# A change to a kernel

A Trainium2 kernel in Tile. Each change is traced through the code before it is run; then its result is given, and at the end why.

## The inputs

From the reference program:

~~~python
D_MODEL = 2048
BATCH = 1
SEQ = 256
DEPTH = 2
N_MIXERS = 2
N_ATTN = (DEPTH + 1) // 2
N_HGRN = DEPTH // 2
ATTN_HEAD_DIM = 64
ATTN_HEADS = D_MODEL // ATTN_HEAD_DIM
ATTN_KV_HEADS = ATTN_HEADS // 8
ATTN_GROUP = ATTN_HEADS // ATTN_KV_HEADS
WINDOW = 128
BLOCK = 128
ATTN_Q_DIM = ATTN_HEADS * ATTN_HEAD_DIM
ATTN_KV_DIM = ATTN_KV_HEADS * ATTN_HEAD_DIM
ATTN_IN_DIM = ATTN_Q_DIM + 2 * ATTN_KV_DIM
ATTN_SCALE = 1.0 / math.sqrt(ATTN_HEAD_DIM)
HGRN_EXPAND = 128
HGRN_HEADS = D_MODEL // HGRN_EXPAND
HGRN_DK = HGRN_EXPAND
HGRN_DV = D_MODEL // HGRN_HEADS
HGRN_FDIM = HGRN_HEADS * HGRN_DK
HGRN_IDIM = HGRN_HEADS * HGRN_DV
HGRN_IN_DIM = 2 * HGRN_FDIM + 2 * HGRN_IDIM
HGRN_SCALE = 1.0 / math.sqrt(HGRN_DK)
CHUNK = 64
D_FF = 4 * D_MODEL
N_MOD = 6
EPS = 1e-6
kernel_name = "hybrid_swa_hgrn2_block"
_first_inputs = setup_inputs
_narrow_inputs = setup_inputs
~~~

The reference program's inputs, by name, type and shape:

~~~text
x: float32 [1, 256, 2048]
c: float32 [1, 2048]
mod_w: float32 [2, 2048, 12288]
mod_b: float32 [2, 12288]
norm_mix: float32 [2, 2048]
norm_mlp: float32 [2, 2048]
attn_w_in: float32 [1, 2048, 2560]
attn_w_out: float32 [1, 2048, 2048]
attn_q_gain: float32 [1, 64]
attn_k_gain: float32 [1, 64]
attn_sinks: float32 [1, 32]
hgrn_w_in: float32 [1, 2048, 8192]
hgrn_w_out: float32 [1, 2048, 2048]
hgrn_o_gain: float32 [1, 16, 128]
hgrn_lb_logits: float32 [2, 2048]
mlp_w1: float32 [2, 2048, 8192]
mlp_w2: float32 [2, 8192, 2048]
~~~

## The kernel

This version passes the check below. Parts that the changes do not touch are left out, as marked.

~~~python
from contextlib import ExitStack
import concourse.bass as bass
import concourse.tile as tile
from concourse import mybir
from concourse._compat import with_exitstack
F32 = mybir.dt.float32
F32R = mybir.dt.float32r
I32 = mybir.dt.int32
AF = mybir.ActivationFunctionType
ALU = mybir.AluOpType
AX = mybir.AxisListType
P = 128
T = 256
D = 2048
KB = 16
F = 8192
NCHUNK = F // D
EPS = 1e-6
HEADS = 32
HD = 64
NQ = 16
# ... lines 22 to 27 stand in the diff
NB = 4
NW = 5
@with_exitstack
def trunk(ctx, tc, a, out):
    nc = tc.nc
    pe, dve, act, sp, pool_q = nc.tensor, nc.vector, nc.scalar, nc.sync, nc.gpsimd
    const = ctx.enter_context(tc.tile_pool(name="const", bufs=1))
    wpool = ctx.enter_context(tc.tile_pool(name="wpool", bufs=NW))
# ... lines 36 to 76 stand in the diff
    dve.tensor_tensor(out=om, in0=l0, in1=l1, op=ALU.max)
    dve.tensor_tensor(out=l0, in0=l0, in1=om, op=ALU.subtract)
    dve.tensor_tensor(out=l1, in0=l1, in1=om, op=ALU.subtract)
    act.activation(out=lbl, in_=lbl, func=AF.Exp)
    dve.tensor_tensor(out=om, in0=l0, in1=l1, op=ALU.add)
# ... lines 82 to 84 left out
    dve.tensor_tensor(out=lb, in0=l0, in1=l1, op=ALU.add)
    dve.tensor_tensor(out=lb, in0=lb, in1=l0, op=ALU.subtract)
    dve.tensor_scalar(out=om, in0=lb, scalar1=-1.0, scalar2=1.0, op0=ALU.mult, op1=ALU.add)
    def rsqrt(v, y, t, b):
        dve.tensor_scalar(out=y.bitcast(I32), in0=v.bitcast(I32), scalar1=-0.5,
                          scalar2=float(0x5F3759DF), op0=ALU.mult, op1=ALU.add)
        dve.tensor_scalar(out=b, in0=v, scalar1=-0.5, scalar2=None, op0=ALU.mult)
        for _ in range(3):
            dve.tensor_tensor(out=t, in0=y, in1=y, op=ALU.mult)
            dve.tensor_tensor(out=t, in0=t, in1=b, op=ALU.mult)
            dve.scalar_tensor_tensor(out=y, in0=t, scalar=1.5, in1=y, op0=ALU.add, op1=ALU.mult)
    seq = []
    wpos = []
    def put(items, mod_items=(), per=None):
        mod_items = list(mod_items)
        n = len(items)
        done = 0
        for i, it in enumerate(items):
            want = -(-len(mod_items) * (i + 1) // n) if per is None else min(len(mod_items), per(i))
            while done < want:
                seq.append(mod_items[done])
                done += 1
            wpos.append(len(seq))
            seq.append(("w", len(wpos) - 1, it))
        seq.extend(mod_items[done:])
    def mods_of(l, which, k0=0, n=KB):
# ... lines 111 to 124 stand in the diff
        if c > 0:
            rest += [a["mlp1a"][(c - 1) * 16 + n] for n in range(16)]
        rest += [a["mlp2"][0, n * NCHUNK + c] for n in range(16)]
    put(rest, mods_of(0, G2) + two(1, SC1, SH1, 0, KB) + mods_of(1, G1))
    put([a["hin"][i] for i in range(64)], (two(1, SC2, SH2, 0, KB))[:26])
    put([a["hout"][n] for n in range(16)], (two(1, SC2, SH2, 0, KB))[26:], per=lambda i: i + 1)
    rest = []
    for c in range(NCHUNK):
        rest += [a["mlp1b"][c * 16 + n] for n in range(16)]
        rest += [a["mlp2"][1, n * NCHUNK + c] for n in range(16)]
    put(rest, mods_of(1, G2), per=lambda i: i // 4 + 1)
# ... lines 136 to 148 stand in the diff
        e = seq[p]
        r = raws.pop(p)
        if e[0] == "m":
# ... lines 152 to 157 stand in the diff
                part = r[:, i * (D // 2):(i + 1) * (D // 2)]
                wh = wpool.tile([P, D // 2], F32R, tag="wh", name="wh")
                wl = wpool.tile([P, D // 2], F32R, tag="wl", name="wl")
                act.copy(out=wh, in_=part)
# ... lines 162 to 172 stand in the diff
            prep_one()
    bg = []
    bgst = {"slot": 0, "n": 0}
    def later(delay, fn):
        bg.append((bgst["slot"] + delay, bgst["n"], fn))
        bgst["n"] += 1
        bg.sort(key=lambda e: (e[0], e[1]))
    def hook():
        bgst["slot"] += 1
        while bg and bg[0][0] <= bgst["slot"]:
            bg.pop(0)[2]()
    def flush():
        while bg:
            hook()
    def mmtile():
        return psum.tile([P, 2 * T], F32, tag="mm", name="mm", bufs=3)
    def wtile(key, kb):
        wh, wl = W[key][kb // KH]
        c = slice((kb % KH) * P, (kb % KH + 1) * P)
        return wh[:, c], wl[:, c]
    def mm_std(op, evac, count=1):
        keys = list(range(st["w"], st["w"] + count))
        ahead(count - 1)
        pss = [mmtile() for _ in keys]
        for kb in range(KB):
            while op[kb] is None:
                hook()
            for i, key in enumerate(keys):
# ... lines 201 to 204 left out
                if (kb * count + i) % 4 == 3:
                    hook()
        for i, key in enumerate(keys):
            evac(pss[i])
            W.pop(key)
        st["w"] += count
        ahead(LAG - 1)
    def three(ps, wh, wl, o, first, last):
        pe.matmul(ps, lhsT=wh, rhs=o[:, :T], start=first, stop=False)
        pe.matmul(ps, lhsT=wh, rhs=o[:, T:2 * T], start=False, stop=False)
        pe.matmul(ps, lhsT=wl, rhs=o[:, :T], start=False, stop=last)
    def mm_u(op, evac):
        key = st["w"]
        ahead(0)
        ps = mmtile()
        for kb in range(KB):
# ... lines 221 to 225 left out
            if kb % 4 == 3:
                hook()
        sc = tmp.tile([P, 1], F32, tag="swc", name="swc", bufs=4)
        dve.tensor_reduce(out=sc, in_=ps[:, T:T + 2], axis=AX.X, op=ALU.add)
        evac(ps[:, :T], sc)
        W.pop(key)
        st["w"] += 1
        ahead(LAG - 1)
    def mm_half(op, half, evac):
        key = st["w"]
        ahead(0)
        ps = mmtile()
        for u in range(2):
            wh, wl = W[key][u]
            for k in range(KH):
                three(ps[:, u * T:(u + 1) * T], wh[:, k * P:(k + 1) * P], wl[:, k * P:(k + 1) * P],
                      op[half * KH + k], k == 0, k == KH - 1)
                if k % 4 == 3:
                    hook()
        evac(ps)
        W.pop(key)
        st["w"] += 1
        ahead(LAG - 1)
    def mm_v(op, half, ps, first, last):
        key = st["w"]
        ahead(0)
        for k in range(KH):
            wh, wl = W[key][k // 4]
            c = slice((k % 4) * T, (k % 4 + 1) * T)
            o = op[half * KH + k]
            for b in range(2):
                f = first and k == 0 and b == 0
                hs = slice(b * P, (b + 1) * P)
# ... lines 259 to 268 left out
    def wt(cols=T, name="w"):
        return tmp.tile([P, cols], F32, tag="w", name=name, bufs=3)
    def total(ps, out_t):
        t = wt()
        act.copy(out=t, in_=ps[:, T:])
        dve.tensor_tensor(out=out_t, in0=ps[:, :T], in1=t, op=ALU.add)
    def hilo(opt, src_t):
        act.copy(out=opt[:, :T], in_=src_t)
        dve.tensor_tensor(out=opt[:, T:2 * T], in0=src_t, in1=opt[:, :T].bitcast(F32), op=ALU.subtract)
    nstate = {}
    def norm_add(kb):
        sq = wt()
# ... lines 281 to 288 left out
    def norm_rstd():
        ss = psum.tile([P, 2], F32, tag="sm", name="sst", bufs=1)
        for b in range(2):
            pe.matmul(ss[:, b:b + 1], lhsT=nstate["sc"][:, b * P:(b + 1) * P], rhs=quad,
                      start=True, stop=True)
        sm = tmp.tile([P, 8], F32, tag="nsm", name="nsm")
        dve.tensor_scalar(out=sm[:, 0:2], in0=ss, scalar1=1.0 / D, scalar2=EPS,
                          op0=ALU.mult, op1=ALU.add)
        rsqrt(sm[:, 0:2], sm[:, 2:4], sm[:, 4:6], sm[:, 6:8])
        dg = tmp.tile([P, T], F32, tag="dg", name="dg", bufs=1)
        for b in range(2):
            dve.tensor_scalar(out=dg[:, b * P:(b + 1) * P], in0=ident, scalar1=sm[:, 2 + b:3 + b],
                              scalar2=None, op0=ALU.mult)
        nstate["dg"] = dg
    def norm_bcast():
        rb = psum.tile([P, T], F32, tag="sm", name="rb", bufs=1)
        pe.matmul(rb, lhsT=ones, rhs=nstate["dg"], start=True, stop=True)
        rbs = tmp.tile([P, T], F32, tag="rbs", name="rbs", bufs=1)
        act.copy(out=rbs, in_=rb)
        return rbs
# ... lines 309 to 311 left out
    gsc = const.tile([P, 4, KB], F32, tag="gsc", name="gsc")
    def mod_bias(l, which, k0=0, n=KB):
        s = mods[:, l, which * 16 + k0: which * 16 + k0 + n]
        dve.tensor_tensor(out=s, in0=s, in1=modb[:, l, which * 16 + k0: which * 16 + k0 + n],
                          op=ALU.add)
    def mod_prep(l, half, k0=0, n=KB):
        sh, sc = (SH1, SC1) if half == 0 else (SH2, SC2)
        mod_bias(l, sh, k0, n)
        mod_bias(l, sc, k0, n)
        g = l * 2 + half
        dve.scalar_tensor_tensor(out=gsc[:, g, k0:k0 + n],
                                 in0=mods[:, l, sc * 16 + k0: sc * 16 + k0 + n], scalar=1.0,
                                 in1=gains[:, g, k0:k0 + n], op0=ALU.add, op1=ALU.mult)
    def make_h(l, half, rbs, kb, s):
        sh = SH1 if half == 0 else SH2
        g = l * 2 + half
        t = tmp.tile([P, T], F32, tag="ht", name="ht", bufs=2)
        dve.scalar_tensor_tensor(out=t, in0=X[kb], scalar=gsc[:, g, kb:kb + 1], in1=rbs,
                                 op0=ALU.mult, op1=ALU.mult)
        shc = mods[:, l, sh * 16 + kb: sh * 16 + kb + 1]
        h = optile(sets[s], kb)
        act.activation(out=h[:, :T], in_=t, func=AF.Identity, bias=shc)
        dve.scalar_tensor_tensor(out=h[:, T:2 * T], in0=t, scalar=shc, in1=h[:, :T].bitcast(F32),
                                 op0=ALU.add, op1=ALU.subtract)
        return h
    sets = ["h", "o"]
    def optile(s, kb, dt=F32R):
        return xpool.tile([P, 2 * T + 2], dt, tag=f"{s}{kb}", name=f"{s}{kb}")
    def make_u(l, half, kb):
        g = gsc[:, l * 2 + half, kb:kb + 1]
        u = optile(sets[0], kb)
        act.activation(out=u[:, :T], in_=X[kb], func=AF.Copy, scale=g)
        act.copy(out=u[:, T:T + 2], in_=ustate["sw"][:, kb, :].bitcast(F32))
        dve.scalar_tensor_tensor(out=u[:, T + 2:], in0=X[kb], scalar=g, in1=u[:, :T].bitcast(F32),
                                 op0=ALU.mult, op1=ALU.subtract)
        return u
    def start_u(l, half):
        sh = SH1 if half == 0 else SH2
        c = mods[:, l, sh * 16: sh * 16 + KB]
        sw = tmp.tile([P, KB, 2], F32R, tag="sw", name="swt", bufs=1)
        act.copy(out=sw[:, :, 0], in_=c)
        dve.tensor_tensor(out=sw[:, :, 1], in0=c, in1=sw[:, :, 0].bitcast(F32), op=ALU.subtract)
        ustate["sw"] = sw
        ustate["next"] = (l, half)
        ustate["U"] = [None] * KB
    def resid(l, which, n, ps):
        y = wt()
        total(ps, y)
        dve.scalar_tensor_tensor(out=X[n], in0=y, scalar=mods[:, l, which * 16 + n: which * 16 + n + 1],
                                 in1=X[n], op0=ALU.mult, op1=ALU.add)
    def evac_res(l, which, n):
        def f(ps):
            resid(l, which, n, ps)
            finish_x(n)
        return f
    ustate = {"U": None, "next": None}
    def finish_x(n):
        if ustate["next"] is not None:
            ustate["U"][n] = make_u(*ustate["next"], n)
        if n < KB - 1:
            later(2, lambda: norm_add(n))
        elif ustate["next"] is None:
            norm_add(n)
# ... lines 375 to 383 stand in the diff
        dist = ap.tile([P, T], F32, tag="dist", name="dist", bufs=1)
        pool_q.dma_start(out=dist, in_=a["dist"])
        kz = [ap.tile([P, 2, T], F32, tag=f"kz{g}", name=f"kz{g}", bufs=1) for g in range(4)]
        for t in kz:
            dve.memset(t, 0.0)
        vnat = ap.tile([P, 2, T], F32, tag="vnat", name="vnat", bufs=1)
        kqs = ap.tile([P, 1], F32, tag="kqs", name="kqs", bufs=1)
        dve.scalar_tensor_tensor(out=kqs, in0=kq[:, 0:1], scalar=HD ** -0.5, in1=kq[:, 1:2],
                                 op0=ALU.mult, op1=ALU.mult)
        sl = [slice(hh * HD, (hh + 1) * HD) for hh in range(2)]
        cut = [slice(0, P), slice(P, 384)]
        qts = {}
        rq = {}
        def flat(t):
            return t.rearrange("p a b -> p (a b)")
        def head_rstd(sqs):
            ss = psum.tile([P, T], F32, tag="sm", name="ssq", bufs=1)
            for u, sq in enumerate(sqs):
                pe.matmul(ss[32 * u:32 * u + 32, :], lhsT=sel, rhs=sq, start=True, stop=True)
            n = 32 * len(sqs)
            sc = wt()
            act.copy(out=sc[:n], in_=ss[:n])
            box = {}
            def fin():
# ... lines 408 to 414 stand in the diff
                        out=v[:, 0, :m].rearrange("p (u b h) -> p u b h", b=2, h=2)[:, :, b, :],
                        in0=tp[:, b, :n].rearrange("p (u c) -> p u c", c=32)[:, :, :2],
                        scalar1=1.0 / HD, scalar2=EPS, op0=ALU.mult, op1=ALU.add)
                rsqrt(v[:, 0, :m], v[:, 1, :m], v[:, 2, :m], v[:, 3, :m])
                return v[:, 1, :]
            return fin
        def evac_k(ps, part):
            ks = ap.tile([P, 2 * T], F32, tag="qt", name="ks", bufs=3)
            dve.tensor_tensor(out=ks, in0=ps, in1=part, op=ALU.add)
            sq = wt(2 * T)
            act.activation(out=sq, in_=ks, func=AF.Square)
            def f1():
                fin = head_rstd([sq[:, u * T:(u + 1) * T] for u in range(2)])
                later(1, lambda: f2(fin))
            def f2(fin):
                r = fin()
                rx = wt(2 * T)
                dve.tensor_copy(out=rx.rearrange("p (c d) -> p c d", d=HD),
                                in_=r[:, :8].unsqueeze(2).to_broadcast([P, 8, HD]))
                later(1, lambda: f3(rx))
            def f3(rx):
                rb = psum.tile([P, 2 * T], F32, tag="sm", name="rbk", bufs=1)
                for i in range(4):
                    pe.matmul(rb[:, i * P:(i + 1) * P], lhsT=rx[:, i * P:(i + 1) * P], rhs=ident,
# ... lines 439 to 442 left out
                for g in range(4):
                    j, hh = divmod(g, 2)
                    act.copy(out=kz[g][sl[hh], hh, :], in_=kn[sl[hh], j, :])
                    pool_q.dma_start(out=kz[g][sl[1 - hh], 1 - hh, :], in_=kn[sl[hh], j, :])
            later(1, f1)
        def evac_q(i, ps, part):
            qt = ap.tile([P, 2 * T], F32, tag="qt", name="qt", bufs=3)
# ... lines 450 to 478 stand in the diff
            for hh in range(2):
                slope = 2.0 ** (-8.0 * (2 * n + hh + 1) / HEADS)
                bt = tmp.tile([P, T], F32, tag="dg", name="bias", bufs=1)
                act.activation(out=bt, in_=dist, func=AF.Copy, scale=slope)
# ... lines 483 to 489 stand in the diff
                                  in_=L[:, :, cut[b]], axis=AX.X, op=ALU.max)
            dve.tensor_tensor(out=m, in0=m, in1=sink2[:, 4 * n:4 * n + 4], op=ALU.max)
            dve.tensor_scalar(out=nm, in0=m, scalar1=-1.0, scalar2=None, op0=ALU.mult)
            dve.tensor_tensor(out=es, in0=sink2[:, 4 * n:4 * n + 4], in1=m, op=ALU.subtract)
            act.activation(out=es, in_=es, func=AF.Exp)
            for hh in range(2):
                for b in range(2):
                    i = 2 * hh + b
                    act.activation(out=Ls[hh][:, cut[b]], in_=Ls[hh][:, cut[b]], func=AF.Exp,
                                   bias=nm[:, i:i + 1], accum_out=l[:, i:i + 1])
            dve.tensor_tensor(out=l, in0=l, in1=es, op=ALU.add)
            dve.reciprocal(out=ri, in_=l)
# ... lines 502 to 509 stand in the diff
            for hh in range(2):
                pt = psum.tile([P, 384], F32, tag="pt", name="pt", bufs=1)
                for i in range(3):
                    pe.transpose(pt[:, i * P:(i + 1) * P], Ls[hh][:, i * P:(i + 1) * P], ident)
                PT = tmp.tile([P, 384], F32, tag="ht", name="PT", bufs=2)
                act.copy(out=PT, in_=pt)
                PTs.append(PT)
            later(DV, lambda: pair_v(n, PTs))
        def pair_v(n, PTs):
            g = n // 4
            pv = psum.tile([P, T], F32, tag="pv", name="pv", bufs=1)
            vc = slice(g * HD, (g + 1) * HD)
            for hh in range(2):
                pe.matmul(pv[sl[hh], :], lhsT=vnat[:, 0, vc], rhs=PTs[hh][:, :T],
                          start=True, stop=False)
            for hh in range(2):
                pe.matmul(pv[sl[hh], P:], lhsT=vnat[:, 1, vc], rhs=PTs[hh][:, T:],
# ... lines 527 to 531 left out
        for p in range(10):
            part = optile("o", p if p < 6 else p + 6, F32)[:, :2 * T]
            parts.append(part)
            if p == 1:
                ps = mmtile()
# ... lines 537 to 547 stand in the diff
                mm_half(H, 1, lambda ps: evac_k(ps, parts[0]))
            elif p == 1:
                ps = mmtile()
                mm_v(H, 1, ps, True, True)
                dve.tensor_tensor(out=flat(vnat), in0=ps, in1=parts[1], op=ALU.add)
                ahead(LAG - 1)
            else:
                mm_half(H, 1, lambda ps: evac_q(p - 2, ps, parts[p]))
        first_out = {}
# ... lines 557 to 563 stand in the diff
        cnt = iter(range(2))
        mm_std(O, lambda ps: ev0(next(cnt))(ps), count=2)
        flush()
    for n in range(2, KB):
        mm_std(O, evac_res(0, G1, n))
    flush()
    def mlp_layer(l, H, last):
        mp_name = f"mlp{l}"
        with tc.tile_pool(name=mp_name, bufs=1) as mp:
# ... lines 573 to 582 left out
            def evac1(A, n):
                def f(ps):
                    t = wt()
# ... lines 586 to 588 left out
            def evac2(c, n):
                def f(ps):
# ... lines 591 to 594 left out
                    t = wt()
                    act.copy(out=t, in_=ps[:, T:])
                    dve.tensor_tensor(out=acc[n], in0=acc[n], in1=t, op=ALU.add)
                    dve.tensor_tensor(out=acc[n], in0=ps[:, :T], in1=acc[n], op=ALU.add)
                    if c == NCHUNK - 1:
                        dve.scalar_tensor_tensor(
                            out=X[n], in0=acc[n], scalar=mods[:, l, G2 * 16 + n: G2 * 16 + n + 1],
                            in1=X[n], op0=ALU.mult, op1=ALU.add)
                        if last:
                            act.dma_start(out=out[n], in_=X[n])
                        else:
                            finish_x(n)
                return f
            for c in range(NCHUNK):
                A = [None] * KB
# ... lines 610 to 627 stand in the diff
                            t2 = wt(2 * T)
                            dve.tensor_tensor(out=t2, in0=ps, in1=parts[p], op=ALU.add)
                            for u in range(2):
                                relu2(A, 2 * p + u, t2[:, u * T:(u + 1) * T])
                        mm_half(H, 1, ev)
                    n0 = 16
                elif c == 0:
                    H, n0 = start_phase(l, 1, UN,
# ... lines 636 to 638 left out
                        t = A[n]
                        dve.scalar_tensor_tensor(out=t, in0=t, scalar=0.0, in1=t,
                                                 op0=ALU.max, op1=ALU.mult)
                        A[n] = optile(sets[1], n)
                        hilo(A[n], t)
# ... lines 644 to 653 stand in the diff
                    mm_std(A, evac2(c, n))
            flush()
    def start_phase(l, half, count, alloc, sink):
        U = ustate["U"]
        ustate["next"] = None
        sets.reverse()
        H, done, box = [], [], {}
        def more_h(n):
            for k in range(len(H), min(KB, n)):
                H.append(make_h(l, half, box["rbs"], k, 0))
        def s2():
            box["rbs"] = norm_bcast()
        def s1():
            norm_rstd()
            later(NB, s2)
        def s0():
            norm_add(KB - 1)
            later(1, s1)
        later(1, s0)
        def evac():
            while done:
                i, ps, sc = done.pop(0)
                t = alloc(i)
                dve.tensor_tensor(out=t, in0=ps, in1=box["rbs"], op=ALU.mult)
                dve.tensor_scalar(out=t, in0=t, scalar1=sc, scalar2=None, op0=ALU.add)
                sink(i, t)
        for i in range(count):
            mm_u(U, lambda ps, sc: done.append((i, ps, sc)))
# ... lines 682 to 685 left out
        return H, count
# ... lines 687 to 690 left out
    pool_q.dma_start(out=cmask, in_=a["cmask"])
    at = [hp.tile([P, T], F32, tag=f"at{i}", name=f"at{i}") for i in range(2)]
    aps = [psum.tile([P, T], F32, tag="sA", name="A", bufs=2) for _ in range(2)]
# ... lines 694 to 697 left out
    def htile(name, bufs=1, cols=T):
# ... lines 699 to 703 left out
    def f_tile(h):
# ... lines 705 to 707 left out
        c = slice((h % 2) * T, (h % 2 + 1) * T)
# ... lines 709 to 713 left out
    def evac_f(h):
        fl, kk = cur["fl"], cur["kk"]
        if h % 2 == 1:
            act.activation(out=fl, in_=fl, func=AF.Sigmoid)
            for j in (h - 1, h):
                dve.tensor_scalar(out=fk[j][0], in0=fk[j][0], scalar1=om[:, j:j + 1],
                                  scalar2=lb[:, j:j + 1], op0=ALU.mult, op1=ALU.add)
            dve.tensor_scalar(out=kk, in0=fl, scalar1=-1.0, scalar2=1.0, op0=ALU.mult, op1=ALU.add)
            act.activation(out=fl, in_=fl, func=AF.Ln)
            for j in (h - 1, h):
                for b in range(2):
                    blk = fk[j][0][:, b * P:(b + 1) * P]
                    dve.tensor_tensor_scan(out=blk, data0=ones, data1=blk, initial=0.0,
                                           op0=ALU.mult, op1=ALU.add)
    def evac_g(h):
        g = gts[h]
        th = wt()
        act.activation(out=th, in_=g, func=AF.Tanh, scale=0.5)
        dve.scalar_tensor_tensor(out=g, in0=th, scalar=1.0, in1=g, op0=ALU.add, op1=ALU.mult)
        dve.tensor_scalar(out=g, in0=g, scalar1=0.5, scalar2=ogain[:, h:h + 1],
                          op0=ALU.mult, op1=ALU.mult)
    def evac_hq(h, ps):
        q = htile("q", 1)
        total(ps, q)
        th = wt()
        act.activation(out=th, in_=q, func=AF.Tanh, scale=0.5)
        dve.scalar_tensor_tensor(out=q, in0=th, scalar=1.0, in1=q, op0=ALU.add, op1=ALU.mult)
        b, kk = fk.pop(h)
        sc = 0.5 * P ** -0.5
        bp = tmp.tile([P, T], F32, tag="dg", name="bp", bufs=1)
# ... lines 744 to 756 left out
        dve.scalar_tensor_tensor(out=qa, in0=q, scalar=sc, in1=qa, op0=ALU.mult, op1=ALU.mult)
# ... lines 758 to 760 left out
        dve.scalar_tensor_tensor(out=c2(bx)[:, :, 64:], in0=c2(q)[:, :, 64:], scalar=sc,
                                 in1=c2(bx)[:, :, 64:], op0=ALU.mult, op1=ALU.mult)
        dve.tensor_tensor(out=kd, in0=kk[:, :P], in1=kd, op=ALU.mult)
        dve.scalar_tensor_tensor(out=qb, in0=q[:, P:], scalar=sc, in1=qb, op0=ALU.mult, op1=ALU.mult)
        later(5, lambda: stage1(h, qa, ka, bx, kd, qb))
    def stage1(h, qa, ka, bx, kd, qb):
        A = aps[h % 2]
        tp = psum.tile([P, P], F32, tag="pt", name="tp", bufs=1)
        pe.transpose(tp, kd, ident)
# ... lines 770 to 779 left out
        act.copy(out=kt, in_=tp)
        dve.copy_predicated(at[h % 2], cmask, A)
        later(2, lambda: stage2(h, kt, qb))
    def stage2(h, kt, qb):
        vn = vns[h // 2]
        vc = slice((h % 2) * P, (h % 2 + 1) * P)
        up = psum.tile([P, P], F32, tag="pt", name="up", bufs=1)
        pe.matmul(up, lhsT=kt, rhs=vn[:, 0, vc], start=True, stop=True)
        S = htile("S", 1, P)
        act.copy(out=S, in_=up)
        on = psum.tile([P, 2, P], F32, tag="pv", name="on", bufs=1)
# ... lines 791 to 794 left out
        later(1, lambda: stage3(h, on, qb, S))
    def stage3(h, on, qb, S):
        pe.matmul(on[:, 1, :], lhsT=qb, rhs=S, start=False, stop=True)
        sm = tmp.tile([P, 8], F32, tag="hsm", name="hsm", bufs=2)
        ob = tmp.tile([P, T], F32, tag="rbs", name="ob", bufs=1)
        for b in range(2):
            act.activation(out=ob[:, b * P:(b + 1) * P], in_=on[:, b, :], func=AF.Square,
                           accum_out=sm[:, b:b + 1])
        dve.tensor_scalar(out=sm[:, 0:2], in0=sm[:, 0:2], scalar1=1.0 / P, scalar2=EPS,
                          op0=ALU.mult, op1=ALU.add)
        rsqrt(sm[:, 0:2], sm[:, 2:4], sm[:, 4:6], sm[:, 6:8])
        for b in range(2):
            act.activation(out=ob[:, b * P:(b + 1) * P], in_=on[:, b, :], func=AF.Copy,
                           scale=sm[:, 2 + b:3 + b])
        later(3, lambda: stage4(h, ob))
    def stage4(h, ob):
        ot = psum.tile([P, T], F32, tag="sm", name="ot", bufs=1)
        for b in range(2):
            pe.transpose(ot[:, b * P:(b + 1) * P], ob[:, b * P:(b + 1) * P], ident)
# ... lines 814 to 824 left out
    H, n0 = start_phase(1, 0, UN, lambda i: f_tile(i) if i < 2 else g_tile(i - 2),
                        lambda i, t: evac_f(i) if i < 2 else evac_g(i - 2))
    for i in range(n0, 64):
        G, r = divmod(i, 8)
        if r < 2:
            mm_std(H, lambda ps: evac_fg(0, 2 * G + r, ps))
        elif r in (2, 6):
            mm_std(H, lambda ps: evac_fg(2, 2 * G + (r - 2) // 4, ps))
        elif r == 3:
            ps = mmtile()
            mm_v(H, 0, ps, True, False)
            ahead(LAG - 1)
        elif r == 4:
            mm_v(H, 1, ps, False, True)
            vn = hp.tile([P, 2, T], F32, tag="vn", name="vn", bufs=2)
            act.copy(out=vn.rearrange("p a b -> p (a b)"), in_=ps)
            vns[G] = vn
            ahead(LAG - 1)
# ... lines 843 to 849 stand in the diff
    mm_std(O, lambda ps: evac_res(1, G1, next(cnt))(ps), count=2)
    flush()
    hpool.close()
    for n in range(2, KB):
        mm_std(O, evac_res(1, G1, n))
    flush()
    mlp_layer(1, None, True)
def layout(inputs):
    import numpy as np
    def units(w, nk):
        k, n = w.shape
        u = w.reshape(nk, KB, P, n // P, P).transpose(3, 0, 2, 1, 4)
        return np.ascontiguousarray(u.reshape((n // P) * nk, P, D))
# ... lines 863 to 874 stand in the diff
        return np.ascontiguousarray(v.reshape(2, n // 2, P, D))
    def vpairs(w):
        v = w.reshape(2, KB // 2, P, w.shape[1] // T, T).transpose(3, 0, 2, 1, 4)
        return np.ascontiguousarray(v.reshape(-1, 2, P, D))
    win = i["attn_w_in"][0]
    kp = halves(units(win[:, D:D + T], 1))
    qp = halves(units(win[:, :D], 1))
    vp = vpairs(win[:, D + T:]).transpose(1, 0, 2, 3)
    r["ain"] = np.concatenate([kp, vp, qp], 1)
    r["aout"] = units(i["attn_w_out"][0], 1)
    hu = units(i["hgrn_w_in"][0], 1)
    hv = vpairs(i["hgrn_w_in"][0][:, 2 * D:3 * D])
    hs = []
    for h in range(0, HG, 2):
        hs += [hu[16 + h], hu[17 + h], hu[48 + h], hv[h // 2, 0], hv[h // 2, 1], hu[h],
               hu[49 + h], hu[h + 1]]
    r["hin"] = np.stack(hs)
    r["hout"] = units(i["hgrn_w_out"][0], 1)
    m1 = units(i["mlp_w1"][0], 1)
    r["m1h"] = halves(m1[:16])
    r["mlp1a"] = np.ascontiguousarray(m1[16:])
# ... lines 896 to 911 stand in the diff
    cur = np.where(ok, -(q - s), -3e38)
    prev = np.where(s > q, -(q + P - s), -3e38)
    r["dist"] = np.concatenate([prev, cur], 1).astype(f)
    cm = np.arange(P)[:, None] <= np.arange(P)[None, :]
    r["cmask"] = np.concatenate([cm, cm], 1).astype(np.int32)
    return r
def kernel(**inputs):
    import numpy as np
# ... lines 920 to 924 left out
    for name, v in r.items():
        key = f"in_{name}_dram"
        arrays[key] = v
        a[name] = nc.dram_tensor(key, v.shape, mybir.dt.from_np(v.dtype), kind="ExternalInput").ap()
# ... lines 929 to 932 left out
    o = np.asarray(res.results[0]["out_dram"]).reshape(D, T)
    return np.ascontiguousarray(o.T).reshape(1, T, D)
~~~

## The check

Each version is built for the chip and then run in the instruction-level simulator with its race detector on. The run must end, and the outputs must be finite and agree with the reference within bounds. A version can fail by a data race, a semaphore race, a deadlock, NaN or inf, wrong values, a read of memory that it has not written, or a refusal by the build. The simulator fills memory that was never written with NaN and refuses most reads of bytes that still belong to an earlier tile. Tile gives a tile its slot at its first write; tiles of one tag take their slots in the order in which the code first writes them, while other ready work may be reordered; a deadlock over slots is found when the kernel is built.

## Change 1, to the kernel above

~~~diff
--- before.py
+++ after.py
@@ -22,6 +22,7 @@
 HG = 16
 NRAW = 5
 LAG = 2
+GA = 12
 DT = 3
 DV = 1
 UN = 3
@@ -36,41 +37,38 @@
     xpool = ctx.enter_context(tc.tile_pool(name="xpool", bufs=1))
     tmp = ctx.enter_context(tc.tile_pool(name="tmp", bufs=2))
     psum = ctx.enter_context(tc.tile_pool(name="psum", bufs=1, space=bass.MemoryType.PSUM))
-    def cload(name, shape, src, dt=F32, eng=None):
-        t = const.tile(shape, dt, tag=name, name=name)
-        (eng or act).dma_start(out=t, in_=src)
-        return t
+    cst = const.tile([P, 547], F32, tag="cst", name="cst")
+    sp.dma_start(out=cst, in_=a["cst"])
     cond = const.tile([P, D], F32, tag="cond", name="cond")
-    X = [xpool.tile([P, T], F32, tag=f"x{k}", name=f"x{k}") for k in range(KB)]
-    modb = cload("modb", [P, 2, 96], a["mod_b"])
-    gains = cload("gains", [P, 4, KB], a["gains"])
-    for k in range(KB):
-        act.dma_start(out=X[k], in_=a["x"][k])
-    kq = cload("kq", [P, 2], a["kq"])
-    ogain = cload("ogain", [P, HG], a["ogain"])
-    lbl = cload("lbl", [P, 2, HG], a["lbl"])
-    sink2 = const.tile([P, 2 * HEADS], F32, tag="sink2", name="sink2")
-    act.dma_start(out=sink2, in_=a["sink2"].to_broadcast([P, 2 * HEADS]))
-    ident = cload("ident", [P, P], a["ident"], eng=pool_q)
-    sel = cload("sel", [P, 32], a["sel"], eng=pool_q)
-    quad = cload("quad", [P, 1], a["quad"], eng=pool_q)
+    xt = [xpool.tile([P, 4, T], F32, tag=f"x{k}", name=f"x{k}") for k in range(4)]
+    X = [xt[k // 4][:, k % 4, :] for k in range(KB)]
+    ccol, ident, sel = cst[:, 0:16], cst[:, 16:144], cst[:, 144:176]
+    kq, ogain, sink2 = cst[:, 176:178], cst[:, 178:194], cst[:, 194:258]
+    lbl = cst[:, 258:290].rearrange("p (a b) -> p a b", a=2)
+    gains = cst[:, 290:354].rearrange("p (a b) -> p a b", a=4)
+    modb = cst[:, 354:546].rearrange("p (a b) -> p a b", a=2)
+    quad = cst[:, 546:547]
     ones = const.tile([P, P], F32, tag="ones", name="ones")
     dve.memset(ones, 1.0)
     epsc = const.tile([P, 1], F32, tag="epsc", name="epsc")
     dve.memset(epsc, EPS)
     mods = const.tile([P, 2, 96], F32, tag="mods", name="mods")
-    crow = wpool.tile([P, D], F32, tag="raw", name="crow", bufs=NRAW)
-    sp.dma_start(out=crow[:1, :], in_=a["c"])
-    cth = wpool.tile([P, D], F32, tag="raw", name="cth", bufs=NRAW)
-    act.activation(out=cth[:1, :], in_=crow[:1, :], func=AF.Tanh, scale=0.5)
-    dve.tensor_scalar(out=cth[:1, :], in0=cth[:1, :], scalar1=0.5, scalar2=0.5,
-                      op0=ALU.mult, op1=ALU.add)
-    dve.tensor_tensor(out=crow[:1, :], in0=crow[:1, :], in1=cth[:1, :], op=ALU.mult)
+    cth = const.tile([P, KB], F32, tag="cth", name="cth")
+    act.activation(out=cth, in_=ccol, func=AF.Tanh, scale=0.5)
+    dve.tensor_scalar(out=cth, in0=cth, scalar1=0.5, scalar2=0.5, op0=ALU.mult, op1=ALU.add)
+    dve.tensor_tensor(out=ccol, in0=ccol, in1=cth, op=ALU.mult)
+    cz = xpool.tile([P, 2 * T + 2], F32, tag="o11", name="cz")[:, :2 * T].rearrange(
+        "p (k m) -> p k m", m=32)
+    dve.memset(cz, 0.0)
+    dve.tensor_copy(out=cz[:, :, 0], in_=ccol)
     for i in range(4):
-        c = slice(i * 512, (i + 1) * 512)
+        cd = tmp.tile([P, 4, P], F32, tag="w", name="cd", bufs=3)
+        for j in range(4):
+            dve.tensor_scalar(out=cd[:, j, :], in0=ident, scalar1=ccol[:, 4 * i + j:4 * i + j + 1],
+                              scalar2=None, op0=ALU.mult)
         cb = psum.tile([P, 2 * T], F32, tag="mm", name="cb", bufs=3)
-        pe.matmul(cb, lhsT=ones[:1, :], rhs=crow[:1, c], start=True, stop=True)
-        act.copy(out=cond[:, c], in_=cb)
+        pe.matmul(cb, lhsT=ones, rhs=cd, start=True, stop=True)
+        act.copy(out=cond[:, i * 2 * T:(i + 1) * 2 * T], in_=cb)
     lb = const.tile([P, HG], F32, tag="lb", name="lb")
     om = const.tile([P, HG], F32, tag="om", name="om")
     l0, l1 = lbl[:, 0, :], lbl[:, 1, :]
@@ -111,14 +109,19 @@
         return [("m", l, which * 16 + j) for j in range(k0, k0 + n)]
     def two(l, w1, w2, k0, n):
         return [e for p in zip(mods_of(l, w1, k0, n), mods_of(l, w2, k0, n)) for e in p]
+    def gsets(sets_, base):
+        return [("g", l, w * 16 + k, q, a["mod_g"][base + s, q])
+                for s, (l, w, k) in enumerate(sets_) for q in range(4)]
     SH1, SC1, G1, SH2, SC2, G2 = range(6)
     KH = KB // 2
     seq += two(0, SC1, SH1, 0, KH)
-    put([a["ain"][0, i] for i in range(10)])
-    seq += two(0, SC1, SH1, KH, KH)
-    put([a["ain"][1, i] for i in range(10)], mods_of(0, G1))
-    put([a["aout"][n] for n in range(16)], two(0, SC2, SH2, 0, KH))
-    put([a["m1h"][0, i] for i in range(8)], two(0, SC2, SH2, KH, KH), per=lambda i: 2 * i)
+    put([a["ain"][0, i] for i in range(10)], two(0, SC1, SH1, KH, KH), per=lambda i: (3 * i) // 2)
+    put([a["ain"][1, i] for i in range(10)],
+        gsets([(0, G1, 4 * s) for s in range(4)], 0), per=lambda i: 4 * ((i + 1) // 2) if i < 9 else 16)
+    put([a["aout"][n] for n in range(16)],
+        gsets([(0, w, k) for k in (0, 4) for w in (SC2, SH2)], 4) + two(0, SC2, SH2, KH, KH),
+        per=lambda i: GA if i < 2 else GA + (i - 1) * (32 - GA) // 14)
+    put([a["m1h"][0, i] for i in range(8)])
     put([a["m1h"][1, i] for i in range(8)])
     rest = []
     for c in range(NCHUNK):
@@ -136,13 +139,17 @@
     raws = {}
     st = {"load": 0, "prep": 0, "w": 0}
     W = {}
+    ready = set()
     def load_to(p):
         while st["load"] <= p and st["load"] < len(seq):
             e = seq[st["load"]]
             r = wpool.tile([P, D], F32, tag="raw", name="raw", bufs=NRAW)
-            sp.dma_start(out=r, in_=a["mod_w"][e[1], e[2]] if e[0] == "m" else e[2])
+            sp.dma_start(out=r, in_=a["mod_w"][e[1], e[2]] if e[0] == "m" else e[-1])
             raws[st["load"]] = r
             st["load"] += 1
+    load_to(1)
+    for k in range(4):
+        sp.dma_start(out=xt[k], in_=a["x"][k])
     def prep_one():
         p = st["prep"]
         load_to(p)
@@ -152,6 +159,8 @@
             dve.tensor_tensor_reduce(out=r, in0=r, in1=cond, scale=1.0, scalar=0.0,
                                      op0=ALU.mult, op1=ALU.add,
                                      accum_out=mods[:, e[1], e[2]:e[2] + 1])
+        elif e[0] == "g":
+            gemv(*e[1:4], r)
         else:
             W[e[1]] = []
             for i in range(2):
@@ -162,11 +171,54 @@
                 dve.tensor_tensor(out=wl, in0=part, in1=wh.bitcast(F32), op=ALU.subtract)
                 W[e[1]].append((wh, wl))
         st["prep"] += 1
+        if e[0] == "m":
+            ready.add(e[1:])
         load_to(p + NRAW)
-    def prep_mods(l, last):
-        n = next(i for i, e in enumerate(seq) if e[0] == "m" and e[1:] == (l, last))
-        while st["prep"] <= n:
-            prep_one()
+    def gemv(l, col, q, r):
+        if q == 0:
+            st["gv"] = mmtile()
+        gv = st["gv"]
+        for k in range(4):
+            pe.matmul(gv[32 * k:32 * k + 32, :], lhsT=cz[:, 4 * q + k, :],
+                      rhs=r[:, k * 2 * T:(k + 1) * 2 * T], start=(q == 0), stop=(q == 3))
+        if q == 3:
+            row = wt(2 * T)
+            act.copy(out=row, in_=gv)
+            def fin():
+                tp = psum.tile([P, 4, P], F32, tag="sm", name="gt", bufs=1)
+                for j in range(4):
+                    pe.transpose(tp[:, j, :], row[:, j * P:(j + 1) * P], ident)
+                dve.tensor_reduce(out=mods[:, l, col:col + 4],
+                                  in_=tp.rearrange("p j (g c) -> p j g c", c=32)[:, :, :, 0],
+                                  axis=AX.X, op=ALU.add)
+                ready.update((l, col + j) for j in range(4))
+            later(1, fin)
+    def prep_mods(l, which, upto=KB):
+        while any((l, which * 16 + k) not in ready for k in range(upto)):
+            if any(e[0] == "m" and e[1:] == (l, which * 16 + k) or e[0] == "g" and e[1] == l
+                   and 0 <= which * 16 + k - e[2] < 4
+                   for k in range(upto) for e in seq[st["prep"]:]):
+                prep_one()
+            else:
+                hook()
+    class Feed:
+        def __init__(self, l, half, rbs):
+            self.a, self.k, self.H = (l, half, rbs), 0, []
+        def poll(self, upto=KB):
+            l, half, rbs = self.a
+            while self.k < upto and all((l, w * 16 + self.k + j) in ready for j in range(2)
+                                        for w in ((SH1, SC1) if half == 0 else (SH2, SC2))):
+                mod_prep(l, half, self.k, 2)
+                for j in range(2):
+                    self.H.append(make_h(l, half, rbs, self.k + j, 0))
+                self.k += 2
+        def need(self, upto):
+            while self.k < upto:
+                l, half, _ = self.a
+                sh, sc = (SH1, SC1) if half == 0 else (SH2, SC2)
+                prep_mods(l, sh, self.k + 2)
+                prep_mods(l, sc, self.k + 2)
+                self.poll(upto)
     def ahead(extra):
         w = min(st["w"] + extra, len(wpos) - 1)
         while st["prep"] <= wpos[w]:
@@ -375,9 +427,9 @@
     for k in range(KB):
         norm_add(k)
     rbs = norm_finish()
-    prep_mods(0, SH1 * 16 + KH - 1)
-    mod_prep(0, 0, 0, KH)
-    H = [make_h(0, 0, rbs, k, 0) for k in range(KH)]
+    feed = Feed(0, 0, rbs)
+    feed.need(KH)
+    H = feed.H
     ahead(LAG - 1)
     O = [None] * KB
     with tc.tile_pool(name="attn", bufs=2) as ap:
@@ -408,7 +460,7 @@
                 tp = psum.tile([P, 2, P], F32, tag="sm", name="sst", bufs=1)
                 for b in range(2):
                     pe.transpose(tp[:, b, :n], sc[:n, b * P:(b + 1) * P], ident[:n, :n])
-                v = ap.tile([P, 4, 16], F32, tag="qw", name="qw", bufs=1)
+                v = ap.tile([P, 4, 8], F32, tag="qw", name="qw", bufs=2)
                 m = 2 * n // 16
                 for b in range(2):
                     dve.tensor_scalar(
@@ -450,29 +502,26 @@
             dve.tensor_tensor(out=qt, in0=ps, in1=part, op=ALU.add)
             sq = wt(2 * T)
             act.activation(out=sq, in_=qt, func=AF.Square)
-            g, half = divmod(i, 2)
             for u in range(2):
                 qts[2 * i + u] = qt[:, u * T:(u + 1) * T]
-            sqs = rq.setdefault(("sq", g), [])
-            sqs += [sq[:, u * T:(u + 1) * T] for u in range(2)]
-            if half == 1:
-                def f1():
-                    fin = head_rstd(sqs)
-                    later(1, lambda: f2(fin))
-                def f2(fin):
-                    rq[g] = fin()
-                    for j in range(4):
-                        later(2 * j, lambda n=4 * g + j: pair(n))
-                later(1, f1)
+            sqs = [sq[:, u * T:(u + 1) * T] for u in range(2)]
+            def f1():
+                fin = head_rstd(sqs)
+                later(1, lambda: f2(fin))
+            def f2(fin):
+                rq[i] = fin()
+                for j in range(2):
+                    later(1 + 2 * j, lambda n=2 * i + j: pair(n))
+            later(1, f1)
         def pair(n):
-            g, r = divmod(n, 4)
+            g, r = n // 4, n % 2
             qt = qts.pop(n)
             S1 = psum.tile([P, 2, T], F32, tag="sA", name="S1", bufs=2)
             S0 = psum.tile([P, 2, P], F32, tag="sA", name="S0", bufs=2)
             pe.matmul(S0, lhsT=qt[:, :P], rhs=kz[g][:, :, :P], start=True, stop=True)
             pe.matmul(S1, lhsT=qt[:, P:], rhs=kz[g], start=True, stop=True)
             Ss = [S0, S1]
-            sm = ap.tile([P, 8, 4], F32, tag="asm", name="asm", bufs=2)
+            sm = ap.tile([P, 5, 4], F32, tag="asm", name="asm", bufs=2)
             m, nm, es, l, ri = (sm[:, i, :] for i in range(5))
             L = ap.tile([P, 2, 384], F32, tag="L", name="L", bufs=2)
             Ls = [L[:, hh, :] for hh in range(2)]
@@ -483,7 +532,7 @@
                 for b in range(2):
                     c = 4 * r + 2 * b + hh
                     dve.scalar_tensor_tensor(out=Ls[hh][:, cut[b]], in0=Ss[b][:, hh, :],
-                                             scalar=rq[g][:, c:c + 1], in1=bt[:, P * (1 - b):],
+                                             scalar=rq[n // 2][:, c:c + 1], in1=bt[:, P * (1 - b):],
                                              op0=ALU.mult, op1=ALU.add)
             for b in range(2):
                 dve.tensor_reduce(out=m.rearrange("p (h b) -> p h b", b=2)[:, :, b],
@@ -502,8 +551,12 @@
             for hh in range(2):
                 for b in range(2):
                     i = 2 * hh + b
-                    dve.tensor_scalar(out=Ls[hh][:, cut[b]], in0=Ls[hh][:, cut[b]],
-                                      scalar1=ri[:, i:i + 1], scalar2=None, op0=ALU.mult)
+                    if b == 0:
+                        act.activation(out=Ls[hh][:, cut[b]], in_=Ls[hh][:, cut[b]], func=AF.Copy,
+                                       scale=ri[:, i:i + 1])
+                    else:
+                        dve.tensor_scalar(out=Ls[hh][:, cut[b]], in0=Ls[hh][:, cut[b]],
+                                          scalar1=ri[:, i:i + 1], scalar2=None, op0=ALU.mult)
             later(DT, lambda: pair_t(n, Ls))
         def pair_t(n, Ls):
             PTs = []
@@ -537,11 +590,11 @@
                 mm_v(H, 0, ps, True, True)
                 act.copy(out=part, in_=ps)
                 ahead(LAG - 1)
+                feed.poll()
             else:
                 mm_half(H, 0, lambda ps: act.copy(out=part, in_=ps))
-        prep_mods(0, SH1 * 16 + KB - 1)
-        mod_prep(0, 0, KH, KH)
-        H += [make_h(0, 0, rbs, k, 0) for k in range(KH, KB)]
+                feed.poll()
+        feed.need(KB)
         ahead(LAG - 1)
         for p in range(10):
             if p == 0:
@@ -557,7 +610,6 @@
         def ev0(j):
             def f(ps):
                 if j == 0:
-                    prep_mods(0, G1 * 16 + KB - 1)
                     mod_bias(0, G1)
                 evac_res(0, G1, j)(ps)
             return f
@@ -610,18 +662,17 @@
                 n0 = 0
                 if c == 0 and l == 0:
                     rbs = norm_finish()
-                    prep_mods(0, SH2 * 16 + KH - 1)
-                    mod_prep(0, 1, 0, KH)
-                    H = [make_h(0, 1, rbs, k, 0) for k in range(KH)]
+                    feed = Feed(0, 1, rbs)
+                    feed.need(KH)
+                    H = feed.H
                     ahead(LAG - 1)
                     parts = []
                     for p in range(8):
                         part = mp.tile([P, 2 * T], F32, tag=f"acc{p}", name=f"part{p}")
                         parts.append(part)
                         mm_half(H, 0, lambda ps: act.copy(out=part, in_=ps))
-                    prep_mods(0, SH2 * 16 + KB - 1)
-                    mod_prep(0, 1, KH, KH)
-                    H += [make_h(0, 1, rbs, k, 0) for k in range(KH, KB)]
+                        feed.poll()
+                    feed.need(KB)
                     ahead(LAG - 1)
                     for p in range(8):
                         def ev(ps):
@@ -644,10 +695,11 @@
                 for n in range(n0, 16):
                     mm_std(H, evac1(A, n))
                 if c == NCHUNK - 1:
-                    prep_mods(l, G2 * 16 + KB - 1)
+                    prep_mods(l, G2)
                     mod_bias(l, G2)
                     if not last:
-                        prep_mods(1, SH1 * 16 + KB - 1)
+                        prep_mods(1, SH1)
+                        prep_mods(1, SC1)
                         mod_prep(1, 0)
                         start_u(1, 0)
                 for n in range(16):
@@ -843,7 +895,8 @@
         else:
             mm_std(H, lambda ps: evac_hq(2 * G + (r - 5) // 2, ps))
     mod_bias(1, G1)
-    prep_mods(1, SH2 * 16 + KB - 1)
+    prep_mods(1, SH2)
+    prep_mods(1, SC2)
     mod_prep(1, 1)
     start_u(1, 1)
     cnt = iter(range(2))
@@ -863,12 +916,14 @@
     f = np.float32
     i = {k: np.asarray(v) for k, v in inputs.items()}
     r = {}
-    r["x"] = np.ascontiguousarray(i["x"][0].T.reshape(KB, P, T))
-    r["c"] = np.ascontiguousarray(i["c"].reshape(1, D))
+    r["x"] = np.ascontiguousarray(i["x"][0].T.reshape(4, 4, P, T).transpose(0, 2, 1, 3))
+    cst = [i["c"].reshape(KB, P).T, np.eye(P, dtype=f)]
+    def gset(col):
+        g = i["mod_w"][0][:, col * P:(col + 4) * P].reshape(4, 4, P, 2 * T)
+        return g.transpose(0, 2, 1, 3).reshape(4, P, D)
+    r["mod_g"] = np.stack([gset(c) for c in (32, 36, 40, 44, 64, 48, 68, 52)])
     r["mod_w"] = np.ascontiguousarray(i["mod_w"].transpose(0, 2, 1).reshape(2, 96, P, D))
-    r["mod_b"] = np.ascontiguousarray(i["mod_b"].reshape(2, 96, P).transpose(2, 0, 1))
     gs = np.stack([i["norm_mix"][0], i["norm_mlp"][0], i["norm_mix"][1], i["norm_mlp"][1]])
-    r["gains"] = np.ascontiguousarray(gs.reshape(4, KB, P).transpose(2, 0, 1))
     def halves(u):
         n = u.shape[0]
         v = u.reshape(n // 2, 2, P, 2, D // 2).transpose(3, 0, 2, 1, 4)
@@ -896,16 +951,17 @@
     r["mlp1b"] = units(i["mlp_w1"][1], 1)
     r["mlp2"] = np.stack([units(i["mlp_w2"][l], NCHUNK) for l in range(2)])
     kg, qg = i["attn_k_gain"][0], i["attn_q_gain"][0]
-    r["kq"] = np.ascontiguousarray(np.stack([np.concatenate([kg, kg]), np.concatenate([qg, qg])], 1))
-    r["sink2"] = np.ascontiguousarray(np.repeat(i["attn_sinks"][0], 2).reshape(1, 2 * HEADS))
-    r["ogain"] = np.ascontiguousarray(i["hgrn_o_gain"][0].T)
-    r["lbl"] = np.ascontiguousarray(i["hgrn_lb_logits"].reshape(2, HG, P).transpose(2, 0, 1))
-    r["ident"] = np.eye(P, dtype=f)
     sel = np.zeros((P, 32), f)
     sel[:HD, 0] = 1
     sel[HD:, 1] = 1
-    r["sel"] = sel
-    r["quad"] = (np.arange(P) % 32 == 0).astype(f).reshape(P, 1)
+    cst += [sel, np.stack([np.concatenate([kg, kg]), np.concatenate([qg, qg])], 1),
+            i["hgrn_o_gain"][0].T,
+            np.broadcast_to(np.repeat(i["attn_sinks"][0], 2), (P, 2 * HEADS)),
+            i["hgrn_lb_logits"].reshape(2, HG, P).transpose(2, 0, 1).reshape(P, 2 * HG),
+            gs.reshape(4, KB, P).transpose(2, 0, 1).reshape(P, 4 * KB),
+            i["mod_b"].reshape(2, 96, P).transpose(2, 0, 1).reshape(P, 192),
+            (np.arange(P) % 32 == 0).astype(f).reshape(P, 1)]
+    r["cst"] = np.concatenate(cst, 1)
     q = np.arange(P)[:, None]
     s = np.arange(P)[None, :]
     ok = s <= q
~~~

### Trace

1. The diff in order.
 - Header: `GA = 12`.
 - Constants: one `cst` [P, 547] with views; `xt` four tiles [P,4,T] with `X` as views; `cz` in xpool tag "o11"; `cd` in tag "w"; `cond` built from `ident` scaled by `ccol`.
 - Sequence: `gsets` items inserted among ain[1] and aout; m1h loses its mod items.
 - Loading: `ready` set, `load_to(1)`, x loads, `e[-1]`.
 - `gemv`: PSUM "mm" tile, `row` in tag "w" (bufs=3), `gt` in PSUM tag "sm" (bufs=1). `prep_mods` is rewritten and `Feed` added.
 - Attention: "qw" [P,4,8] bufs=2, per-unit `head_rstd`, `rq[n // 2]`, asm [P,5,4], one normalization on ScalarE.
 - Later hunks: `feed.poll`/`need`, `prep_mods` calls, host layout.

2. `cst` columns: 16, +128=144, +32=176, +2=178, +16=194, +64=258, +32=290, +64=354, +192=546, +1=547. The host list runs c, eye, sel, kq, ogain, sinks, lbl, gains, mod_b, quad, so every view matches. x is reshaped to [4,P,4,T], which matches `xt[k // 4][:, k % 4, :]`. Both close.

3. `cond`: `cd[p,j,m] = ident[p,m] * c[(4i+j)*128+p]`, and `ones` sums over p, so each row holds c[(4i+j)*128+m]. The values are right. The output is [P,512] and the rhs is [P,4,128]; element counts agree, and whether the builder demands equal ranks is not shown.

4. gemv arithmetic. `mod_g[s,q]` is [p, k, 512 columns], with input row (4q+k)*128+p. `cz[:, 4q+k, 0]` holds that same c block, and the other 31 columns are zero. Output partitions 32k..32k+31 form one quadrant, with `start=(q == 0)` on each. By the Trainium skill's PSUM page a first matmul clears only the bank times the quadrants that it writes, so four starts in one bank do not clear each other. The transpose puts quadrant row 32g in column 32g; the reduce over g sums the k blocks. Host columns 32,36,40,44,64,48,68,52 match the order G1, then SC2/SH2 at 0, then at 4. Closes.

5. head_rstd with two squares: n=64, m=8, u=2, and v holds 8 columns. Index `c = 4*r+2*b+hh` with r=n%2 has a maximum of 7. `rq[n // 2]` is written in f2, which schedules those pairs afterwards. "qw" for unit i+2 comes about eight hooks after unit i, past its pairs at +3 and +5. asm uses five rows. Closes.

6. Does `cz` outlive the O tile of tag "o11"? Items g12 to g15 are prepared only after the first two aout units in code order, while O[11] must be written before those units' kb=11 matmuls. O[11]'s slot therefore waits for gemvs that come later in the code. These need raw slots and an "mm" slot after ps0 and ps1 have been first written. Weight halves 0 are freed after kb=7, and five raw slots let g12..g15 load. So g12..g15 can be moved ahead of kb=11 when ready. This is possible trouble, not a proven cycle.

7. Where are the first twelve aout gemv items prepared? Weight numbers: ain[0] 0..9, ain[1] 10..19, aout 20... `per` gives GA=12 for i<2, so 12 items stand before weight 20. The unit p=8 of the second pass is weight 18. On its end `st["w"] += 1` makes 19, and `ahead(LAG - 1)` = `ahead(1)` prepares through `wpos[20]`. All 12 "g" items run in that one call, with no `hook()` in the printed `prep_one` path for "g".

8. What does that write in tag "w" (bufs=3)? Just before it, `evac_q(6)` wrote `sq = wt(2 * T)` and queued `later(1, f1)`. Then q==3 occurs three times: rows A, B, C, each `act.copy(out=row, in_=gv)` and `later(1, fin)`. First-write order in "w" is sq, A, B, C. C can take sq's slot only after sq's readers, the two `ss` matmuls in f1.

9. The next hook. Entries are sorted by slot, then number; f1 was queued before the three fins, all at the same slot. f1 calls `head_rstd`: `ss` in PSUM tag "sm", bufs=1, is written by matmuls from sq. This frees sq, so C gets its slot. Now the three "w" slots hold A, B, C. Next comes `sc = wt()` and `act.copy(out=sc[:n], in_=ss[:n])`. Then fin A writes `tp = psum.tile(..., tag="sm", name="gt", bufs=1)` from row A.

10. Can any of those go first? `sc` needs a slot of "w", so one of A, B, C must be released. Row A is released only after the transposes of fin A. Those write `gt`, which needs the single "sm" slot. That slot belongs to `ss` until its only reader, the copy into `sc`, has run. So sc → row A → gt → ss → sc: a closed ring. Reordering other ready work does not break it: within "sm", ss precedes gt by code order, and within "w", A, B, C precede sc. Rows B and C need the same "sm" slot through their own gt. Any extra "w" tile from a pair running at that hook would also stand behind A, B, C and cannot release them.

11. Checked against the smaller bursts: during ain[1] only four items (one set) are prepared per call, so "w" holds sq, one row and sc: three slots, and no ring. The ring comes only from the triple set before aout[0].

12. Remaining places. `prep_mods` terminates, since each missing column has either an item in seq or a queued fin. `mod_bias(0, G1)` follows its fins, issued many hooks earlier. ScalarE Copy with a [P,1] scale is a form already used by `make_u`. `Feed` emits H in order, two at a time.

13. Weighing: step 10's ring does not depend on timing, while the concerns of steps 3 and 6 are only possible. The forecast is a slot deadlock found while the kernel is scheduled at build, at the three gemv sets ahead of the first aout weight.

Verdict before the run: it deadlocks (chance of passing: 7 in 100).

### Result

The version deadlocked.

~~~text
DeadlockException: Deadlock detected!
Tile gt_2595 (needed by I-2596, InstMatmult from kernel.py::190) is waiting for a slot of tag 'sm' of pool 'psum' (bufs=1); all of that tag's slots are held by ssq_2590.
Tile bias_2684 (needed by I-2685, InstActivation from kernel.py::531) is waiting for a slot of tag 'dg' of pool 'tmp' (bufs=1); all of that tag's slots are held by bias_2680.
Tile S0_2753 (needed by I-2754, InstMatmult from kernel.py::521) is waiting for a slot of tag 'sA' of pool 'psum' (bufs=2); all of that tag's slots are held by S0_2675, S1_2674.
Tile w_2593 (needed by I-2594, InstTensorCopy from kernel.py::457) is waiting for a slot of tag 'w' (without tag= or offset=, a tile's tag is its name) of pool 'tmp' (bufs=3); all of that tag's slots are held by w_2471, w_2498, w_2525.
Tile mm_3060 (needed by I-3061, InstMatmult from kernel.py::254) is waiting for a slot of tag 'mm' (without tag= or offset=, a tile's tag is its name) of pool 'psum' (bufs=3); all of that tag's slots are held by mm_2742, mm_2743, mm_3019.
Tile wh_3046 (needed by I-3048, InstTensorCopy from kernel.py::170) is waiting for a slot of tag 'wh' (without tag= or offset=, a tile's tag is its name) of pool 'wpool' (bufs=5); all of that tag's slots are held by wh_2533, wh_2736, wh_3026, wh_3030, wh_3042.
Tile raw_3224 (needed by I-3225, InstDMACopy from kernel.py::147) is waiting for a slot of tag 'raw' (without tag= or offset=, a tile's tag is its name) of pool 'wpool' (bufs=5); all of that tag's slots are held by raw_2537, raw_3034, raw_3050, raw_3120, raw_3180.
If the tiles on a line above must be live at the same time, raise bufs= for their tag or give some of them another tag.
  line 986, in kernel: with tile.TileContext(nc) as tc:
~~~

## Trying a fix

Step 10 found it: `gt_2595` waits for `ssq_2590` in 'sm', and `w_2593`, the copy's target, waits behind rows `w_2471`, `w_2498`, `w_2525`. Each row must be drained before the next is written, so `fin` has to be issued at once, needing no extra space.

~~~diff
--- before.py
+++ after.py
@@ -193,5 +193,5 @@
                                   axis=AX.X, op=ALU.add)
                 ready.update((l, col + j) for j in range(4))
-            later(1, fin)
+            fin()
     def prep_mods(l, which, upto=KB):
         while any((l, which * 16 + k) not in ready for k in range(upto)):
~~~

Each row's transposes now precede the next row and the queued `ss` in code order. Row C can take row A's slot, and every `gt` is freed by its own reduce, so the ring opens without new tiles. Columns become ready sooner, after their writer. What remains is step 6: `cz` must be released by the last set before `O[11]`. The message suggests those gemvs already moved ahead, so passing is likely, unless a numerical fault was hidden. Chance of passing: 83 in 100.

The patched version passed the check.

The pass confirms the ring and the patch, and settles step 6, since `cz` stays in "o11"; it was not run on a chip. The patch cures the fault for the check. It gives up the hook between a row's copy and its transposes. "Each row must be drained before the next is written" is too strong: two undrained rows leave `sc` a slot once `sq` is released, and a separate tag could serve if space allowed.

## Why change 1 failed

The rule is the check's: tiles of one tag are first written in code order. The build deadlocks when all of a tag's slots are held, and the work that releases each of those tiles waits in another tag for a slot, where every holder can be released only after a tile that stands behind them in the first tag has been written. Here `bufs=3` for "w" and `bufs=1` for "sm" set the limits. Before the change `prep_one` took no tile of either tag: a modulation item was reduced straight into `mods`.

On a chip. The build stops while the instructions are being ordered, so no program exists and nothing reaches a chip.

The trace in hindsight. Steps 7 to 10 decided it. The recount holds: `per` gives 12 for the first two aout units, and steps of 4 during ain[1]. Step 3's doubt about ranks is settled, since the patched version keeps the `cd` matmul and passes. Step 6's doubt is settled too: the patched version keeps `cz` in tag "o11" and the later "g" items, and the build finds no cycle there. That `O[11]` is a tile of tag "o11" is inferred, since the lines that write `O` are left out.

To carry over. When a change defers the release of pool tiles to a queued callback, count how many such tiles can be written before that callback is run, and check whether work issued before it needs both that tag and the slots which the release must use.
